# A change to a kernel

A Trainium2 kernel in Tile. Each change is traced through the code before it is run; then its result is given, and at the end why.

## The inputs

From the reference program:

~~~python
D_MODEL = 1024
BATCH = 1
SEQ = 2048
DEPTH = 1
CHUNK = 64
MIX_WIDTH = D_MODEL
POOL_WIDTH = MIX_WIDTH // 2
POOL_WINDOWS = (2, 4, 8, 16)
POOL_GROUPS = len(POOL_WINDOWS)
POOL_GROUP_DIM = POOL_WIDTH // POOL_GROUPS
DN_WIDTH = MIX_WIDTH - POOL_WIDTH
DN_HEADS = 4
DN_HEAD_DIM = DN_WIDTH // DN_HEADS
CONV_K = 4
IN_COLS = POOL_WIDTH + 4 * DN_WIDTH + 2 * DN_HEADS
MEM_LEN = 256
XA_HEADS = 4
XA_HEAD_DIM = D_MODEL // XA_HEADS
D_FF = 4 * D_MODEL
EPS = 1e-6
kernel_name = "hymba_pool_gdn_memxattn_layer"
_drawn_inputs = setup_inputs
def setup_inputs(seed: int = 0) -> dict:
    key = jax.random.key(seed)
    ks = jax.random.split(key, 24)
    def nrm(k, shape, scale):
        return jax.random.normal(k, shape, jnp.float32) * scale
    def gain(k, shape):
        return 1.0 + 0.05 * jax.random.normal(k, shape, jnp.float32)
    L = DEPTH
    return {
        "x": nrm(ks[0], (BATCH, SEQ, D_MODEL), 1.0),
        "mem": nrm(ks[1], (BATCH, MEM_LEN, D_MODEL), 1.0),
        "norm_mix_g": gain(ks[2], (L, D_MODEL)),
        "w_in": nrm(ks[3], (L, D_MODEL, IN_COLS), D_MODEL ** -0.5),
        "w_pool": nrm(ks[4], (L, POOL_GROUPS, POOL_GROUP_DIM, POOL_GROUP_DIM), POOL_GROUP_DIM ** -0.5),
        "pool_scale": gain(ks[5], (L, POOL_WIDTH)),
        "conv_w": nrm(ks[6], (L, CONV_K, 3 * DN_WIDTH), CONV_K ** -0.5),
        "a_log": jnp.log(jax.random.uniform(ks[7], (L, DN_HEADS), jnp.float32, 1.0, 16.0)),
        "dt_bias": 0.5 + 0.1 * jax.random.normal(ks[8], (L, DN_HEADS), jnp.float32),
        "dn_out_norm_g": gain(ks[9], (L, DN_HEAD_DIM)),
        "w_out": nrm(ks[10], (L, MIX_WIDTH, D_MODEL), MIX_WIDTH ** -0.5),
        "norm_xattn_g": gain(ks[11], (L, D_MODEL)),
        "mem_norm_g": gain(ks[12], (L, D_MODEL)),
        "w_xq": nrm(ks[13], (L, D_MODEL, D_MODEL), D_MODEL ** -0.5),
        "w_xk": nrm(ks[14], (L, D_MODEL, D_MODEL), D_MODEL ** -0.5),
        "w_xv": nrm(ks[15], (L, D_MODEL, D_MODEL), D_MODEL ** -0.5),
        "w_xo": nrm(ks[16], (L, D_MODEL, D_MODEL), D_MODEL ** -0.5),
        "norm_mlp_g": gain(ks[17], (L, D_MODEL)),
        "w_up": nrm(ks[18], (L, D_MODEL, D_FF), D_MODEL ** -0.5),
        "w_down": nrm(ks[19], (L, D_FF, D_MODEL), D_FF ** -0.5),
        "final_norm_g": gain(ks[20], (D_MODEL,)),
    }
def setup_inputs(seed=0):
    import zlib
    import numpy as np
    out = dict(_drawn_inputs(seed))
    spreads = {}
    factors = {'dt_bias': 8.0,
     'dn_out_norm_g': 3.243,
     'norm_xattn_g': 8.0,
     'mem_norm_g': 8.0,
     'norm_mlp_g': 6.526}
    for name, (base, spread) in spreads.items():
        noise = np.random.default_rng([zlib.crc32(name.encode()), seed]).standard_normal(out[name].shape)
        drawn = base * np.exp(spread * noise) if base else spread * noise
        out[name] = __import__('jax').numpy.asarray(drawn.astype(out[name].dtype))
    for name, factor in factors.items():
        out[name] = (out[name] * factor).astype(out[name].dtype)
    return out
~~~

## The kernel

This version passes the check below. Parts that the changes do not touch are left out, as marked.

~~~python
from contextlib import ExitStack
import concourse.bass as bass
import concourse.tile as tile
from concourse import bass_utils, mybir
from concourse.masks import make_identity
from concourse._compat import with_exitstack
F32 = mybir.dt.float32
F32R = mybir.dt.float32r
BF16 = mybir.dt.bfloat16
AF = mybir.ActivationFunctionType
ALU = mybir.AluOpType
P = 128
S = 2048
D = 1024
DFF = 4096
MEM = 256
H = 4
TB = 512
NB = S // TB
NT = TB // P
KC = D // P
EPS = 1e-6
WINDOWS = (2, 4, 8, 16)
C_U, C_Q, C_K, C_V, C_Z = 0, 512, 1024, 1536, 2048
SW = 1056
G1, K1, K2, Q1, V1, HN, VO, TS, ND, PD = 3, 3, 2, 4, 5, (17, 17, 17, 16), 4, 0, 3, 1
@with_exitstack
def hymba_layer(ctx: ExitStack, tc: tile.TileContext, x, mem, norm_mix_g, w_in, w_pool, pool_scale, conv_w,
                a_log, dt_bias, dn_out_norm_g, w_out, norm_xattn_g, mem_norm_g, w_xq, w_xk, w_xv, w_xo,
                norm_mlp_g, w_up, w_down, final_norm_g, out):
    nc = tc.nc
    x, mem, out = x[0], mem[0], out[0]
    w_in, w_pool, conv_w, w_out = w_in[0], w_pool[0], conv_w[0], w_out[0]
    w_xq, w_xk, w_xv, w_xo, w_up, w_down = w_xq[0], w_xk[0], w_xv[0], w_xo[0], w_up[0], w_down[0]
    const = ctx.enter_context(tc.tile_pool(name="const", bufs=1))
    wp = ctx.enter_context(tc.tile_pool(name="wp", bufs=3))
    sm = ctx.enter_context(tc.tile_pool(name="sm", bufs=2))
    dram = ctx.enter_context(tc.tile_pool(name="dram", bufs=1, space=bass.MemoryType.DRAM))
    ps_acc = ctx.enter_context(tc.tile_pool(name="ps_acc", bufs=4, space=bass.MemoryType.PSUM))
    ps_tr = ctx.enter_context(tc.tile_pool(name="ps_tr", bufs=2, space=bass.MemoryType.PSUM))
    ps_dl = ctx.enter_context(tc.tile_pool(name="ps_dl", bufs=2, space=bass.MemoryType.PSUM))
    yT_d = [dram.tile([D, TB], F32, tag=f"yT_d{i}", name=f"yT_d{i}") for i in range(NB)]
    wop_d = dram.tile([TB, D], F32, tag="wop_d", name="wop_d")
    wqk_d = dram.tile([D, D], F32, tag="wqk_d", name="wqk_d")
# ... lines 45 to 50 stand in the diff
        return ps_tr.tile([P, 512], F32, tag="tr", name=nm)
    def dl_tile(nm):
        return ps_dl.tile([P, 512], F32, tag="dl", name=nm)
    ident = const.tile([P, P], F32, tag="ident", name="ident")
    make_identity(nc, ident)
    ones = const.tile([P, P], F32, tag="ones", name="ones")
    nc.vector.memset(ones, 1.0)
    mhalf = const.tile([P, 16], F32, tag="mhalf", name="mhalf")
    nc.vector.memset(mhalf, -0.5)
    def wsplit(src, a, n, nm):
        raw = wp.tile([P, SW], F32, tag="w32", name=f"ws_{nm}")[:, :a * n]
        nc.sync.dma_start(raw.rearrange("p (a n) -> p a n", a=a), src)
        hi = wp.tile([P, SW], F32R, tag="whi", name=f"wh_{nm}")[:, :a * n]
        lo = wp.tile([P, SW], F32R, tag="wlo", name=f"wl_{nm}")[:, :a * n]
        split_ps(hi, lo, raw)
        return hi.rearrange("p (a n) -> p a n", a=a), lo.rearrange("p (a n) -> p a n", a=a)
    def split_ps(hi, lo, ps, gain=None):
        if gain is None:
            nc.scalar.copy(hi, ps)
            nc.vector.tensor_tensor(lo, ps, hi.bitcast(F32), ALU.subtract)
        else:
            nc.scalar.activation(hi, ps, AF.Copy, scale=gain)
            nc.vector.scalar_tensor_tensor(lo, ps, gain, hi.bitcast(F32), ALU.mult, ALU.subtract)
    def mm3(ps, lh, ll, rh, rl, first, last):
        nc.tensor.matmul(ps, lhsT=lh, rhs=rh, start=first, stop=False)
        nc.tensor.matmul(ps, lhsT=lh, rhs=rl, start=False, stop=False)
        nc.tensor.matmul(ps, lhsT=ll, rhs=rh, start=False, stop=last)
    def powmh(dst, src, add):
        nc.scalar.activation(dst, src, AF.Copy, bias=add)
        nc.gpsimd.tensor_tensor(dst, dst, mhalf[:, :dst.shape[-1]], ALU.pow)
    def rms_scale(dst, src, nm):
        ss = sm.tile([P, 1], F32, tag="ss", name=f"ss_{nm}", bufs=4)
        nc.scalar.activation(dst, src, AF.Square, scale=1.0 / 32, accum_out=ss)
        rs = sm.tile([P, 1], F32, tag="rs", name=f"rs_{nm}", bufs=4)
# ... lines 85 to 91 stand in the diff
    with ExitStack() as actx:
        dp = actx.enter_context(tc.tile_pool(name="dp", bufs=1))
        d2 = actx.enter_context(tc.tile_pool(name="d2", bufs=2))
        def transposed_operand(src_tiles, ntok, gain, nm):
            res = []
            per = 512 // ntok
            for d0 in range(0, KC, per):
                hi = hp.tile([P, 512], F32R, tag="hhi", name=f"hhi_{nm}_{d0}")
                lo = hp.tile([P, 512], F32R, tag="hlo", name=f"hlo_{nm}_{d0}")
                for dd in range(per):
                    d = d0 + dd
                    pt = tr_tile(f"ptr_{nm}_{d}")
                    for t, st in enumerate(src_tiles):
                        nc.tensor.transpose(pt[:, t * P:(t + 1) * P], st[:, d * P:(d + 1) * P], ident)
                    sl = slice(dd * ntok, (dd + 1) * ntok)
                    split_ps(hi[:, sl], lo[:, sl], pt[:, :ntok], gain[:, d:d + 1])
                    res.append((hi[:, sl], lo[:, sl]))
            return res
        threads = []
        def step():
            for th in list(threads):
                try:
                    next(th)
                except StopIteration:
                    threads.remove(th)
# ... lines 117 to 119 left out
        def hold(n):
            for _ in range(n):
                yield
        class Blk:
            pass
        def x_load(b):
            bk = Blk()
            bk.xts = []
            for t in range(NT):
                xt = xp.tile([P, D], F32, tag="xt", name=f"xt_{b}_{t}")
                nc.sync.dma_start(xt, x[b * TB + t * P:b * TB + (t + 1) * P, :])
                jk = d2.tile([P, D], BF16, tag="jk", name=f"jk_{b}_{t}", bufs=1)
                rs = rms_scale(jk, xt, f"x{b}_{t}")
# ... lines 133 to 139 stand in the diff
        nc.tensor.transpose(gps[:, :KC], gst, ident[:KC, :KC])
# ... lines 141 to 161 stand in the diff
        Dm = dp.tile([P, 16, P], F32, tag="Dm", name="Dm")
        nc.vector.memset(Dm, 0.0)
        halo = dp.tile([P, 12, 3], F32, tag="halo", name="halo")
        nc.vector.memset(halo, 0.0)
        uhalo = dp.tile([P, 4, 15], F32, tag="uhalo", name="uhalo")
        nc.vector.memset(uhalo, 0.0)
        VR = 77
        vec = const.tile([P, VR], F32, tag="vec", name="vec")
        g_xat, g_mem, g_mlp = vec[:, 0:8], vec[:, 8:16], vec[:, 16:24]
        g_psc, g_dn = vec[:, 24:28], vec[:, 28:29]
        g_cv = vec[:, 29:77].rearrange("p (j c) -> p j c", j=4)
# ... lines 173 to 179 stand in the diff
                r0 += n
            nc.sync.dma_start(vst[r0:r0 + 48, :], conv_w.rearrange("j (c p) -> (j c) p", p=P))
            nc.sync.dma_start(dtb, dt_bias.partition_broadcast(P))
            nc.sync.dma_start(nega, a_log.partition_broadcast(P))
            vps = tr_tile("vps")
            nc.tensor.transpose(vps[:, :VR], vst, ident[:VR, :VR])
            nc.vector.tensor_copy(vec, vps[:, :VR])
            nc.scalar.activation(nega, nega, AF.Exp)
            nc.vector.tensor_scalar_mul(nega, nega, -1.0)
        def proj_tm(b, bk, c0, n, done):
            if b == 0 and n == 264:
                ws = ws0
            else:
                ws = [wsplit(w_in_v[:, 4 * i:4 * i + 4, c0:c0 + n], 4, n, f"in{b}_{c0}_{i}") for i in range(2)]
            for t in range(NT):
                ps = acc_tile(f"ptm{b}_{c0}_{t}")
                for k in range(KC):
                    wh, wl = ws[k // 4]
                    mm3(ps[:, :n], bk.hn[k][0][:, t * P:(t + 1) * P], bk.hn[k][1][:, t * P:(t + 1) * P],
                        wh[:, k % 4, :], wl[:, k % 4, :], k == 0, k == KC - 1)
                done(t, ps)
                yield
        def proj_cm(b, bk, c0, done):
            for cc in range(0, 512, 256):
                ws = [wsplit(w_in_v[:, 4 * i:4 * i + 4, c0 + cc:c0 + cc + 256], 4, 256, f"in{b}_{c0 + cc}_{i}")
                      for i in range(2)]
                for c in range(2):
                    ps = acc_tile(f"pcm{b}_{c0 + cc}_{c}")
                    for k in range(KC):
                        wh, wl = ws[k // 4]
# ... lines 210 to 275 left out
            raw = cvp.tile([P, 527], F32, tag="raw", name=f"raw_{b}_{ch}")
# ... lines 277 to 466 left out
        def y_tile(b, bk, t):
# ... lines 468 to 485 left out
            py = tr_tile(f"py_{b}_{t}")
            for h in range(H):
                nc.tensor.transpose(py[:, h * P:(h + 1) * P], zt[t][:, h, :], ident)
            yst = d2.tile([P, H, P], F32, tag="wv", name=f"yst_{b}_{t}")
            nc.scalar.activation(yst, py.rearrange("p (h c) -> p h c", h=H), AF.Copy, scale=g_dn)
            nc.scalar.dma_start(yT_d[b][TB:D, t * P:(t + 1) * P].rearrange("(h p) s -> p h s", p=P), yst)
        def pool_group(b, g, ps):
            w = WINDOWS[g]
            raw = cvp.tile([P, 527], F32, tag="raw", name=f"rawu_{b}_{g}")
            nc.gpsimd.tensor_copy(raw[:, 0:15], uhalo[:, g, :])
            nc.scalar.copy(raw[:, 15:527], ps)
            if b < NB - 1:
                nc.gpsimd.tensor_copy(uhalo[:, g, :], raw[:, 512:527])
            cur, sh, off = raw, 1, 0
            while sh < w:
                nxt = cvp.tile([P, 527], F32, tag="cac" if sh in (1, 4) else "sT", name=f"pl_{b}_{g}_{sh}")
                off += sh
                nc.gpsimd.tensor_tensor(nxt[:, off:527], cur[:, off:527], cur[:, off - sh:527 - sh], ALU.add)
                cur, sh = nxt, sh * 2
            po = cvp.tile([P, 527], F32, tag="cac", name=f"po_{b}_{g}")
            nc.vector.scalar_tensor_tensor(po[:, 0:512], cur[:, 15:527], 1.0 / w, raw[:, 15:527],
                                           ALU.mult, ALU.subtract)
            if b == 0:
                nc.vector.tensor_tensor(po[:, 0:w], cur[:, 15:15 + w], invc[:, 0:w], ALU.mult)
                nc.vector.tensor_tensor(po[:, 0:w], po[:, 0:w], raw[:, 15:15 + w], ALU.subtract)
            nc.gpsimd.dma_start(yT_d[b][g * P:(g + 1) * P, :], po[:, 0:512])
        hcnt = [0]
        def ht(nm):
            hcnt[0] ^= 1
# ... lines 515 to 525 stand in the diff
            yield
            for g in range(4):
                wpT = nxt
                if g < 3:
                    nxt = transposed(g + 1)
                for hf in range(2):
                    wo = ht(f"wo_{g}_{hf}")
                    nc.sync.dma_start(wo, w_out[g * P:(g + 1) * P, hf * 512:(hf + 1) * 512])
                    wn = ht(f"wn_{g}_{hf}")
                    pw = acc_tile(f"pw_{g}_{hf}")
                    nc.tensor.matmul(pw, lhsT=wpT, rhs=wo, start=True, stop=True)
                    nc.scalar.copy(wn, pw)
                    nc.scalar.dma_start(wop_d[g * P:(g + 1) * P, hf * 512:(hf + 1) * 512], wn)
                yield
        def mem_proj(wsrc, dst, nm):
            mts = []
            for t in range(2):
                ss = sm.tile([P, 2], F32, tag="ss2", name=f"ss2_{nm}_{t}")
                halves = []
                for i in range(2):
                    mt = ht(f"mt_{nm}_{t}_{i}")
                    nc.sync.dma_start(mt, mem[t * P:(t + 1) * P, i * 512:(i + 1) * 512])
                    jk = d2.tile([P, 512], BF16, tag="jk", name=f"jkm_{nm}_{t}_{i}", bufs=1)
                    nc.scalar.activation(jk, mt, AF.Square, scale=1.0 / 32, accum_out=ss[:, i:i + 1])
                    halves.append(mt)
                rs = sm.tile([P, 1], F32, tag="rs", name=f"rsm_{nm}_{t}", bufs=4)
                nc.gpsimd.tensor_tensor(rs, ss[:, 0:1], ss[:, 1:2], ALU.add)
                powmh(rs, rs, EPS)
                for mt in halves:
                    nc.vector.tensor_scalar_mul(mt, mt, rs)
# ... lines 556 to 559 left out
                hi = hp.tile([P, 512], F32R, tag="hhi", name=f"mhi_{nm}_{d0}")
                lo = hp.tile([P, 512], F32R, tag="hlo", name=f"mlo_{nm}_{d0}")
# ... lines 562 to 591 left out
                hi = hp.tile([P, 512], F32R, tag="hhi", name=f"{nm}hi_{i}")
                lo = hp.tile([P, 512], F32R, tag="hlo", name=f"{nm}lo_{i}")
# ... lines 594 to 600 left out
            def prep(h):
                qs = []
                for i in range(4):
                    q_ = ht(f"wq_{h}_{i}").rearrange("p (k e) -> p k e", k=2)
                    nc.sync.dma_start(q_, wq_v[:, 2 * i:2 * i + 2, h * 256:(h + 1) * 256])
                    qs.append(q_)
                wqT = []
                for e in range(2):
                    hi = wp.tile([P, SW], F32R, tag="whi", name=f"wqh_{h}_{e}")
                    lo = wp.tile([P, SW], F32R, tag="wlo", name=f"wql_{h}_{e}")
                    for i in range(2):
                        pt = tr_tile(f"pwq_{h}_{e}_{i}")
                        for k in range(4):
                            nc.tensor.transpose(pt[:, k * P:(k + 1) * P],
                                                qs[2 * i + k // 2][:, k % 2, e * P:(e + 1) * P], ident)
                        split_ps(hi[:, i * 512:(i + 1) * 512], lo[:, i * 512:(i + 1) * 512], pt)
                    wqT.append((hi, lo))
                return wqT
# ... lines 619 to 651 left out
        for b in range(NB):
# ... lines 653 to 690 left out
            else:
# ... lines 692 to 694 left out
                opp = rctx.enter_context(tc.tile_pool(name="opp", bufs=8, side="right", reuse_waits="tile"))
        def op_tile(b, nm):
            pool = opp if b % 2 == 0 else hp
            return (pool.tile([P, TB], F32R, tag="hhi", name=f"{nm}h"),
                    pool.tile([P, TB], F32R, tag="hlo", name=f"{nm}l"))
        def gemm_tm(op, wsrc, nk, evac, nm, split_end=False):
            for hf in range(2):
                pss = [acc_tile(f"{nm}a{hf}_{t}") for t in range(NT)]
                def part(t, k2, wh, wl):
                    for kk in range(2):
                        k = k2 + kk
                        oh, ol = op[k]
                        mm3(pss[t], oh[:, t * P:(t + 1) * P], ol[:, t * P:(t + 1) * P], wh[:, kk, :], wl[:, kk, :],
                            k == 0, k == nk - 1)
                end = nk - 4 if split_end and hf == 1 else nk
                for k2 in range(0, end, 2):
                    wh, wl = wsplit(wsrc(k2, hf), 2, 512, f"{nm}{hf}_{k2}")
                    for t in range(NT):
                        part(t, k2, wh, wl)
                    yield
                ws = [wsplit(wsrc(k2, hf), 2, 512, f"{nm}{hf}_{k2}") for k2 in range(end, nk, 2)]
                for t in range(NT):
                    for i, (wh, wl) in enumerate(ws):
                        part(t, end + 2 * i, wh, wl)
                    evac(t, hf, pss[t])
        def row_pair(w):
            v = w.rearrange("(k p) c -> p k c", p=P)
            return lambda k2, hf: v[:, k2:k2 + 2, hf * 512:(hf + 1) * 512]
        def norm_T(b, gain, key):
            hs, nm = st[b]["h"], f"{key}{b}"
            ts = []
            for t in range(NT):
                hn_ = bp["tp"].tile([P, D], F32, tag="hn", name=f"hn{nm}_{t}", bufs=4)
                rs = rms_scale(hn_, hs[t], f"{nm}_{t}")
                nc.vector.tensor_scalar_mul(hn_, hs[t], rs)
                ts.append(hn_)
            res = st[b][key] = []
            yield from hold(ND)
            for d in range(KC):
                hi, lo = op_tile(b, f"{nm}_{d}")
                pt = tr_tile(f"pn{nm}_{d}")
                for t in range(NT):
                    nc.tensor.transpose(pt[:, t * P:(t + 1) * P], ts[t][:, d * P:(d + 1) * P], ident)
                split_ps(hi, lo, pt, gain[:, d:d + 1])
# ... lines 739 to 744 stand in the diff
        wqk_r, vwo_r, wdn_r = row_pair(wqk_d), row_pair(vwo_d), row_pair(w_down)
        wup_v = w_up.rearrange("(k p) c -> p k c", p=P)
        def stage_out(b):
            ops = []
            for k2 in range(0, KC, 2):
                for i in range(2):
# ... lines 751 to 757 stand in the diff
                    ops.append((hi, lo))
                yield
            def load_h():
                if "h" not in st[b]:
                    hs = [bp["hpl"].tile([P, D], F32, tag="h", name=f"h{b}_{t}") for t in range(NT)]
                    parts = ((nc.sync, 0, 512), (nc.gpsimd, 512, D)) if b == 0 else ((nc.gpsimd, 0, D),)
                    for eng, c0, c1 in parts:
                        for t in range(NT):
                            eng.dma_start(hs[t][:, c0:c1], x[b * TB + t * P:b * TB + (t + 1) * P, c0:c1])
                    st[b]["h"] = hs
                return st[b]["h"]
            if "hpl" in bp:
                load_h()
            def evac(t, hf, ps):
                hs = load_h()
                sl = slice(hf * 512, (hf + 1) * 512)
                nc.vector.tensor_tensor(hs[t][:, sl], ps, hs[t][:, sl], ALU.add)
# ... lines 775 to 789 stand in the diff
                nc.vector.tensor_reduce(mx, psv, mybir.AxisListType.X, ALU.max)
                nc.vector.tensor_scalar_mul(mx, mx, -0.0625)
                sx = sm.tile([P, 2], F32, tag="sx", name=f"sx{b}_{t}_{hf}", bufs=4)
                for i in range(2):
                    nc.scalar.activation(pr[:, i, :], psv[:, i, :], AF.Exp, bias=mx[:, i:i + 1],
                                         scale=0.0625, accum_out=sx[:, i:i + 1])
                nc.vector.reciprocal(sx, sx)
                for i in range(2):
                    nc.vector.tensor_scalar_mul(pr[:, i, :], pr[:, i, :], sx[:, i:i + 1])
            yield from gemm_tm(st[b]["q"], wqk_r, KC, evac, f"s{b}")
        def stage_pt(b):
            prs = st[b]["pr"]
            pT = st[b]["pT"] = []
            yield from hold(PD)
            for c in range(KC):
                hi, lo = op_tile(b, f"p{b}_{c}")
                pt = tr_tile(f"pp{b}_{c}")
                for t in range(NT):
                    nc.tensor.transpose(pt[:, t * P:(t + 1) * P],
                                        prs[c // 4][t][:, c // 2 % 2, c % 2 * P:c % 2 * P + P], ident)
                split_ps(hi, lo, pt)
                pT.append((hi, lo))
                if c % 2 == 1:
                    yield
        def stage_pv(b):
            hs = st[b]["h"]
            def evac(t, hf, ps):
# ... lines 817 to 875 stand in the diff
            if n >= VO:
                next(first)
        for _ in range(4):
            if threads:
                next(first)
                step()
                for _ in range(TS):
# ... lines 883 to 916 stand in the diff
_OUTS = [((1, S, D), 'float32')]
def kernel(**inputs):
    import numpy as _np
    import concourse.bacc as _bacc
    import concourse.tile as _tile
    from concourse import mybir as _mybir
    from concourse.bass_utils import run_bass_kernel_spmd as _run
    nc = _bacc.Bacc("TRN2", target_bir_lowering=False, num_devices=1)
    arrays, args = {}, []
    for name in _INS:
        a = _np.ascontiguousarray(inputs[name])
        arrays[f"in_{name}_dram"] = a
        args.append(nc.dram_tensor(f"in_{name}_dram", a.shape, _mybir.dt.from_np(a.dtype), kind="ExternalInput").ap())
    for i, (shape, dtype) in enumerate(_OUTS):
        dt = _mybir.dt.from_np(_np.dtype(dtype))
        args.append(nc.dram_tensor(f"out_{i}_dram", shape, dt, kind="ExternalOutput").ap())
# ... lines 933 to 937 left out
~~~

## The check

Each version is built for the chip and then run in the instruction-level simulator with its race detector on. The run must end, and the outputs must be finite and agree with the reference within bounds. A version can fail by a data race, a semaphore race, a deadlock, NaN or inf, wrong values, a read of memory that it has not written, or a refusal by the build. The simulator fills memory that was never written with NaN and refuses most reads of bytes that still belong to an earlier tile. Tile gives a tile its slot at its first write; tiles of one tag take their slots in the order in which the code first writes them, while other ready work may be reordered; a deadlock over slots is found when the kernel is built. The race detector takes semaphore waits and drains, with what follows from them, as order. Queue order serves between TensorE's matmuls and transposes, except in the row-tile case below; on another engine it does not order a compute instruction's write after an earlier compute instruction's read, whatever the distance. It also counts as data races, when nothing orders them, two engines on one PSUM bank and 32-partition quadrant, reads included; two matmuls from different row tiles of one tiling mode into one bank and quadrant; and two Pool instructions in which different Q7 cores both read or both write the same 16 partitions, the cores being counted from each operand's start partition. A wait on an engine's compute instruction covers its earlier compute instructions. Most reads of SBUF or PSUM bytes last written under another tensor's name are refused, padding included.

## Change 1, to the kernel above

~~~diff
--- before.py
+++ after.py
@@ -45,6 +45,10 @@
     vwo_d = dram.tile([D, D], F32, tag="vwo_d", name="vwo_d")
     kTm_d = dram.tile([D, MEM], F32, tag="kTm_d", name="kTm_d")
     vTm_d = dram.tile([D, MEM], F32, tag="vTm_d", name="vTm_d")
+    h_d = [dram.tile([TB, D], F32, tag=f"h_d{i}", name=f"h_d{i}") for i in range(NB)]
+    n3_d = [dram.tile([D, TB], F32, tag=f"n3_d{i}", name=f"n3_d{i}") for i in range(NB)]
+    nT_d = [dram.tile([7, 2, P, 2048], F32, tag=f"nT_d{i}", name=f"nT_d{i}") for i in range(NB // 2)]
+    wdT_d = [dram.tile([7, 2, P, 2048], F32, tag=f"wdT_d{i}", name=f"wdT_d{i}") for i in range(DFF // D)]
     def acc_tile(nm):
         return ps_acc.tile([P, 512], F32, tag="acc", name=nm)
     def tr_tile(nm):
@@ -85,7 +89,8 @@
         powmh(rs, ss, EPS)
         return rs
     w_in_v = w_in.rearrange("(k p) c -> p k c", p=P)
-    hp = ctx.enter_context(tc.tile_pool(name="hp", bufs=8, side="right"))
+    hctx = ctx.enter_context(ExitStack())
+    hp = hctx.enter_context(tc.tile_pool(name="hp", bufs=8, side="right"))
     rctx = ctx.enter_context(ExitStack())
     xp = rctx.enter_context(tc.tile_pool(name="xp", bufs=4, side="right"))
     cvp = rctx.enter_context(tc.tile_pool(name="cvp", bufs=2, side="right"))
@@ -133,7 +138,7 @@
                 nc.vector.tensor_scalar_mul(xt, xt, rs)
                 bk.xts.append(xt)
             return bk
-        gst = sm.tile([P, P], F32, tag="wpT", name="gst")[:KC, :]
+        gst = dp.tile([P, P], F32, tag="wpT", name="gst", bufs=2)[:KC, :]
         nc.scalar.dma_start(gst, norm_mix_g.rearrange("o (k p) -> (o k) p", p=P))
         nxt_blk = x_load(0)
         gps = tr_tile("gps")
@@ -141,21 +146,21 @@
         g_mix = const.tile([P, KC], F32, tag="g_mix", name="g_mix")
         nc.vector.tensor_copy(g_mix, gps[:, :KC])
         ws0 = [wsplit(w_in_v[:, 4 * i:4 * i + 4, C_Z + 256:C_Z + 520], 4, 264, f"in0_{C_Z + 256}_{i}") for i in range(2)]
-        inc4 = const.tile([P, H, P], F32, tag="inc4", name="inc4")
+        inc4 = dp.tile([P, H, P], F32, tag="inc4", name="inc4")
         nc.gpsimd.memset(inc4, 1.0)
         nc.gpsimd.affine_select(out=inc4, in_=inc4, pattern=[[0, H], [1, P]], base=0, channel_multiplier=-1,
                                 compare_op=ALU.is_ge, fill=0.0)
-        gt = const.tile([P, P], F32, tag="gt", name="gt")
+        gt = dp.tile([P, P], F32, tag="gt", name="gt")
         nc.gpsimd.memset(gt, 1.0)
         nc.gpsimd.affine_select(out=gt, in_=gt, pattern=[[-1, P]], base=-1, channel_multiplier=1,
                                 compare_op=ALU.is_ge, fill=0.0)
-        gtr = const.tile([P, P], F32R, tag="gtr", name="gtr")
+        gtr = dp.tile([P, P], F32R, tag="gtr", name="gtr")
         nc.gpsimd.tensor_copy(gtr, gt)
-        offm = const.tile([P, P], F32, tag="offm", name="offm")
+        offm = dp.tile([P, P], F32, tag="offm", name="offm")
         nc.vector.memset(offm, 1.0)
         for q4 in range(4):
             nc.vector.memset(offm[32 * q4:32 * q4 + 32, 32 * q4:32 * q4 + 32], 0.0)
-        invc = const.tile([P, 16], F32, tag="invc", name="invc")
+        invc = dp.tile([P, 16], F32, tag="invc", name="invc")
         for j in range(16):
             nc.vector.memset(invc[:, j:j + 1], 1.0 / (j + 1))
         Sst = dp.tile([P, H, P], F32, tag="Sst", name="Sst")
@@ -173,7 +178,7 @@
         dtb = const.tile([P, H], F32, tag="dtb", name="dtb")
         nega = const.tile([P, H], F32, tag="nega", name="nega")
         def load_consts():
-            vst = sm.tile([P, P], F32, tag="wpl", name="vst")[:VR, :]
+            vst = dp.tile([P, P], F32, tag="wpl", name="vst", bufs=2)[:VR, :]
             r0 = 0
             for src, n in ((norm_xattn_g, 8), (mem_norm_g, 8), (norm_mlp_g, 8), (pool_scale, 4), (dn_out_norm_g, 1)):
                 nc.sync.dma_start(vst[r0:r0 + n, :], src.rearrange("o (k p) -> (o k) p", p=P))
@@ -515,11 +520,11 @@
             return hp.tile([P, 512], F32, tag="hhi" if hcnt[0] else "hlo", name=nm)
         def w_pool_out():
             def transposed(g):
-                wpl = sm.tile([P, P], F32, tag="wpl", name=f"wpl_{g}")
+                wpl = dp.tile([P, P], F32, tag="wpl", name=f"wpl_{g}", bufs=2)
                 nc.sync.dma_start(wpl, w_pool[g])
                 pwt = tr_tile(f"pwt_{g}")
                 nc.tensor.transpose(pwt[:, :P], wpl, ident)
-                wpT = sm.tile([P, P], F32, tag="wpT", name=f"wpT_{g}")
+                wpT = dp.tile([P, P], F32, tag="wpT", name=f"wpT_{g}", bufs=2)
                 nc.scalar.activation(wpT, pwt[:, :P], AF.Copy, scale=g_psc[:, g:g + 1])
                 return wpT
             nxt = transposed(0)
@@ -739,6 +744,49 @@
                 res.append((hi, lo))
                 if d % 2 == 1:
                     yield
+        def norm_raw(b):
+            hs, nm = st[b]["h"], f"m{b}"
+            ts = []
+            for t in range(NT):
+                hn_ = bp["tp"].tile([P, D], F32, tag="hn", name=f"hn{nm}_{t}", bufs=4)
+                rs = rms_scale(hn_, hs[t], f"{nm}_{t}")
+                nc.vector.tensor_scalar_mul(hn_, hs[t], rs)
+                ts.append(hn_)
+                nc.sync.dma_start(h_d[b][t * P:(t + 1) * P, :], hs[t])
+            yield from hold(ND)
+            for d in range(KC):
+                pt = tr_tile(f"pn{nm}_{d}")
+                for t in range(NT):
+                    nc.tensor.transpose(pt[:, t * P:(t + 1) * P], ts[t][:, d * P:(d + 1) * P], ident)
+                nr = bp["apl"].tile([P, TB], F32, tag="lo" if b % 2 else "hi", name=f"nr{b}_{d}")
+                nc.scalar.activation(nr, pt, AF.Copy, scale=g_mlp[:, d:d + 1])
+                nc.sync.dma_start(n3_d[b][d * P:(d + 1) * P, :], nr)
+                if d % 2 == 1:
+                    yield
+        def combos(srcs, dst, nm):
+            for c in range(4):
+                y11, y12, y21, y22 = [bp["prp"].tile([P, TB], F32, tag="pw", name=f"pw_{nm}_{c}_{i}", bufs=7)
+                                      for i in range(4)]
+                for t_, (kh, nh) in ((y11, (0, 0)), (y12, (0, 1)), (y21, (1, 0)), (y22, (1, 1))):
+                    nc.sync.dma_start(t_, srcs(kh * 4 + c, nh))
+                t1, t2, t4 = [bp["prp"].tile([P, TB], F32, tag="pw", name=f"pt_{nm}_{c}_{i}", bufs=7) for i in range(3)]
+                nc.gpsimd.tensor_tensor(t1, y12, y11, ALU.subtract)
+                nc.gpsimd.tensor_tensor(t2, y22, t1, ALU.subtract)
+                nc.gpsimd.tensor_tensor(t4, y21, t2, ALU.subtract)
+                nc.gpsimd.tensor_tensor(y12, y22, y12, ALU.subtract)
+                sl = slice(c % 2 * TB, c % 2 * TB + TB)
+                sh = slice(1024 + c % 2 * TB, 1024 + c % 2 * TB + TB)
+                for j, t_ in ((1, y11), (2, y21), (3, y22), (5, t1), (6, t2), (7, y12), (4, t4)):
+                    hi = bp["prp"].tile([P, TB], F32R, tag="ph", name=f"ph_{nm}_{c}_{j}", bufs=3)
+                    nc.scalar.copy(hi, t_)
+                    nc.vector.tensor_tensor(t_, t_, hi.bitcast(F32), ALU.subtract)
+                    nc.sync.dma_start(dst[j - 1, c // 2, :, sl], hi.bitcast(F32))
+                    nc.sync.dma_start(dst[j - 1, c // 2, :, sh], t_)
+                yield
+        def combos_n3(sb):
+            return combos(lambda k, nh: n3_d[2 * sb + nh][k * P:(k + 1) * P, :], nT_d[sb], f"n{sb}")
+        def combos_wd(g):
+            return combos(lambda k, nh: w_down[g * D + k * P:g * D + (k + 1) * P, nh * TB:(nh + 1) * TB], wdT_d[g], f"w{g}")
         st = [dict() for _ in range(NB)]
         bp = {}
         wop_v, wor_v = row_pair(wop_d), row_pair(w_out)
@@ -751,7 +799,7 @@
                     if b == 0:
                         raw = ht(f"ys_{b}_{k2 + i}")
                     else:
-                        raw = bp["apl"].tile([P, TB], F32, tag="hi", name=f"ys_{b}_{k2 + i}")
+                        raw = bp["apl"].tile([P, TB], F32, tag="lo" if b % 2 else "hi", name=f"ys_{b}_{k2 + i}")
                     (nc.gpsimd if b == 0 else nc.sync).dma_start(raw, yT_d[b][(k2 + i) * P:(k2 + i + 1) * P, :])
                     hi, lo = op_tile(b, f"y{b}_{k2 + i}")
                     split_ps(hi, lo, raw)
@@ -775,15 +823,9 @@
             yield from gemm_tm(ops, lambda k2, hf: wop_v(k2, hf) if k2 < 4 else wor_v(k2, hf), KC, evac, f"o{b}")
         def stage_sc(b):
             prs = st[b]["pr"] = [[None] * NT for _ in range(2)]
-            whole = [None] * NT
             def evac(t, hf, ps):
                 psv = ps.rearrange("p (h m) -> p h m", h=2)
-                if b < 2:
-                    pr = bp["apl"].tile([P, TB], F32, tag="lo" if b else "hi", name=f"pr{b}_{t}_{hf}")
-                else:
-                    if hf == 0:
-                        whole[t] = bp["tp"].tile([P, D], F32, tag="hn", name=f"pr{b}_{t}", bufs=4)
-                    pr = whole[t][:, hf * TB:(hf + 1) * TB]
+                pr = bp["apl"].tile([P, TB], F32, tag="lo" if b % 2 else "hi", name=f"pr{b}_{t}_{hf}")
                 pr = pr.rearrange("p (h m) -> p h m", h=2)
                 prs[hf][t] = pr
                 mx = sm.tile([P, 2], F32, tag="mx", name=f"mx{b}_{t}_{hf}", bufs=4)
@@ -817,59 +859,6 @@
                 sl = slice(hf * 512, (hf + 1) * 512)
                 nc.vector.tensor_tensor(hs[t][:, sl], ps, hs[t][:, sl], ALU.add)
             yield from gemm_tm(st[b]["pT"], vwo_r, KC, evac, f"v{b}")
-        def stage_mlp(b, qt):
-            n3, hs = st[b]["m"], st[b]["h"]
-            aT = []
-            for f2 in range(qt * 8, qt * 8 + 8, 2):
-                ws = [wsplit(wup_v[:, 4 * i:4 * i + 4, f2 * P:(f2 + 2) * P], 4, 256, f"up{b}_{f2}_{i}") for i in range(2)]
-                for ff in range(2):
-                    ps = dl_tile(f"pup{b}_{f2}_{ff}")
-                    for k in range(KC):
-                        wh, wl = ws[k // 4]
-                        mm3(ps, wh[:, k % 4, ff * P:(ff + 1) * P], wl[:, k % 4, ff * P:(ff + 1) * P],
-                            n3[k][0], n3[k][1], k == 0, k == KC - 1)
-                    r_ = bp["tp"].tile([P, TB], F32, tag="r", name=f"r{b}_{f2}_{ff}")
-                    nc.scalar.activation(r_, ps, AF.Relu)
-                    nc.vector.tensor_tensor(r_, r_, r_, ALU.mult)
-                    hi = bp["apl"].tile([P, TB], F32R, tag="hi", name=f"ah{b}_{f2}_{ff}")
-                    lo = bp["apl"].tile([P, TB], F32R, tag="lo", name=f"al{b}_{f2}_{ff}")
-                    split_ps(hi, lo, r_)
-                    aT.append((hi, lo))
-                    yield
-            def evac(t, hf, ps):
-                sl = slice(hf * 512, (hf + 1) * 512)
-                nc.vector.tensor_tensor(hs[t][:, sl], ps, hs[t][:, sl], ALU.add)
-            half = [None] * NT
-            def finish(t):
-                ss, o_ = half[t]
-                rows = out[b * TB + t * P:b * TB + (t + 1) * P, :]
-                nc.scalar.activation(o_[:, :512], o_[:, :512], AF.Copy, scale=ss)
-                nc.sync.dma_start(rows[:, :512], o_[:, :512])
-                nc.vector.scalar_tensor_tensor(o_[:, 512:], hs[t][:, 512:], ss, gfin[:, 512:], ALU.mult, ALU.mult)
-                nc.sync.dma_start(rows[:, 512:], o_[:, 512:])
-            def fin_evac(t, hf, ps):
-                evac(t, hf, ps)
-                sl = slice(hf * 512, (hf + 1) * 512)
-                if hf == 0:
-                    o_ = bp["tp"].tile([P, D], F32, tag="hn", name=f"of{b}_{t}", bufs=4)
-                    s0 = sm.tile([P, 1], F32, tag="fs", name=f"fs{b}_{t}", bufs=4)
-                    nc.scalar.activation(o_[:, 512:], hs[t][:, sl], AF.Square, scale=1.0 / 32, accum_out=s0)
-                    nc.gpsimd.tensor_scalar_add(s0, s0, EPS)
-                    nc.vector.tensor_tensor(o_[:, sl], hs[t][:, sl], gfin[:, sl], ALU.mult)
-                    half[t] = (s0, o_)
-                    return
-                s0, o_ = half[t]
-                ss = sm.tile([P, 1], F32, tag="ss", name=f"fr{b}_{t}", bufs=4)
-                nc.scalar.activation(o_[:, sl], hs[t][:, sl], AF.Square, scale=1.0 / 32, accum_out=ss)
-                nc.vector.tensor_tensor(ss, ss, s0, ALU.add)
-                nc.gpsimd.tensor_tensor(ss, ss, mhalf[:, :1], ALU.pow)
-                half[t] = (ss, o_)
-                if t > 0:
-                    finish(t - 1)
-                if t == NT - 1:
-                    finish(t)
-            yield from gemm_tm(aT, lambda k2, hf: wdn_r(qt * 8 + k2, hf), 8, fin_evac if qt == 3 else evac, f"d{b}_{qt}",
-                               split_end=b == NB - 1 and qt == 3)
         first = stage_out(0)
         for n, _ in enumerate(mem_vo()):
             step()
@@ -883,34 +872,188 @@
                     step()
         while threads:
             step()
-    for nm, nb_ in (("hpl", 8), ("tp", 2), ("apl", 10), ("gfp", 1)):
-        bp[nm] = ctx.enter_context(tc.tile_pool(name=nm, bufs=nb_, reuse_waits="tile"))
-    def run(main, side=iter(())):
+    bp["hpl"] = ctx.enter_context(tc.tile_pool(name="hpl", bufs=8, reuse_waits="tile"))
+    bctx = ctx.enter_context(ExitStack())
+    for nm, nb_ in (("tp", 4), ("apl", 8), ("prp", 7)):
+        bp[nm] = bctx.enter_context(tc.tile_pool(name=nm, bufs=nb_, reuse_waits="tile"))
+    def run(main, *sides):
         for _ in main:
-            next(side, None)
-        for _ in side:
-            pass
-    gfin = bp["gfp"].tile([P, D], F32, tag="gfin", name="gfin")
-    nc.gpsimd.dma_start(gfin, final_norm_g.partition_broadcast(P))
+            for sd in sides:
+                next(sd, None)
+        for sd in sides[:1]:
+            for _ in sd:
+                pass
+    def chain_of(*gens):
+        for g_ in gens:
+            yield from g_
+    bg = chain_of(combos_wd(0), combos_wd(1), combos_wd(2), combos_wd(3), combos_n3(0))
+    def slow():
+        while True:
+            for _ in range(3):
+                yield
+            next(bg, None)
+    bgs = slow()
     run(first)
-    run(stage_out(1), norm_T(0, g_xat, "q"))
-    run(stage_sc(0), norm_T(1, g_xat, "q"))
-    run(stage_sc(1), stage_pt(0))
-    run(stage_pv(0), stage_pt(1))
-    run(stage_pv(1), norm_T(0, g_mlp, "m"))
-    for b in range(NB):
-        nb = b + 1 if b + 1 < NB else None
-        mid = nb and b > 0
-        run(stage_mlp(b, 0))
-        if mid:
-            run(stage_out(nb))
-        run(stage_mlp(b, 1), norm_T(nb, g_xat, "q") if mid else iter(()))
-        if mid:
-            run(stage_sc(nb))
-        run(stage_mlp(b, 2), stage_pt(nb) if mid else iter(()))
-        if mid:
-            run(stage_pv(nb))
-        run(stage_mlp(b, 3), norm_T(nb, g_mlp, "m") if nb else iter(()))
+    run(stage_out(1), norm_T(0, g_xat, "q"), bgs)
+    run(stage_sc(0), norm_T(1, g_xat, "q"), bgs)
+    run(stage_sc(1), stage_pt(0), bgs)
+    run(stage_pv(0), stage_pt(1), bgs)
+    run(stage_pv(1), norm_raw(0), bgs)
+    run(stage_out(2), norm_raw(1), bgs)
+    run(stage_out(3), norm_T(2, g_xat, "q"), bgs)
+    run(stage_sc(2), norm_T(3, g_xat, "q"), bgs)
+    run(stage_sc(3), stage_pt(2), bgs)
+    run(stage_pv(2), stage_pt(3), bgs)
+    run(stage_pv(3), norm_raw(2), bgs)
+    for _ in bg:
+        pass
+    for _ in norm_raw(3):
+        pass
+    for _ in combos_n3(1):
+        pass
+    bctx.close()
+    rctx.close()
+    hctx.close()
+    ap_ = ctx.enter_context(tc.tile_pool(name="ap", bufs=10, reuse_waits="tile"))
+    wx = ctx.enter_context(tc.tile_pool(name="wx", bufs=3, reuse_waits="tile"))
+    gfp = ctx.enter_context(tc.tile_pool(name="gfp", bufs=1, reuse_waits="tile"))
+    win = [ctx.enter_context(tc.tile_pool(name=f"win{i}", bufs=2, side="right", reuse_waits="tile")) for i in range(2)]
+    gfin = gfp.tile([P, D], F32, tag="gfin", name="gfin")
+    nc.sync.dma_start(gfin, final_norm_g.partition_broadcast(P))
+    ORDER = (1, 2, 6, 7, 5, 4, 3)
+    steps = [(sb, g, kind, j) for sb in range(NB // 2) for g in range(DFF // D) for kind in ("u", "d") for j in ORDER]
+    mac = {}
+    def macro(n):
+        return mac.setdefault(steps[n][:3], {})
+    def wtile(pool, tag, nm, dt=F32, **kw):
+        return pool.tile([P, 1024], dt, tag=tag, name=nm, **kw)
+    nraw = [0]
+    def loads(n):
+        sb, g, kind, j = steps[n]
+        m, nm = macro(n), f"{n}"
+        if kind == "u" and j in (1, 2, 6):
+            for q in {1: ("11",), 2: ("12",), 6: ("21", "22")}[j]:
+                k0, f0 = (4 if q[1] == "2" else 0), g * D + (TB if q[0] == "2" else 0)
+                m[q] = []
+                for i in range(2):
+                    tag = ("w32", "whi", "wlo", "wx")[nraw[0] % 4]
+                    nraw[0] += 1
+                    t_ = (wx if tag == "wx" else wp).tile([P, SW if tag != "wx" else 1024], F32, tag=tag,
+                                                         name=f"x{q}_{nm}_{i}")[:, :1024]
+                    nc.sync.dma_start(t_.rearrange("p (k f) -> p k f", k=2), wup_v[:, k0 + 2 * i:k0 + 2 * i + 2, f0:f0 + TB])
+                    m[q].append(t_)
+        src = nT_d[sb] if kind == "u" else wdT_d[g]
+        T = m.setdefault("T", {})[j] = []
+        for i in range(2):
+            th = wtile(win[n % 2], "th", f"th_{nm}_{i}", F32R)
+            tl = wtile(win[n % 2], "tl", f"tl_{nm}_{i}", F32R)
+            nc.sync.dma_start(th.bitcast(F32), src[j - 1, i, :, :1024])
+            nc.sync.dma_start(tl.bitcast(F32), src[j - 1, i, :, 1024:])
+            T.append((th, tl))
+    def prep(n):
+        sb, g, kind, j = steps[n]
+        m, nm = macro(n), f"{n}"
+        if kind == "d" and j == 1:
+            up = mac[(sb, g, "u")]
+            m["11"], m["12"], m["21"], m["22"] = up["c11"], up["c21"], up["c12"], up["c22"]
+        eng = nc.gpsimd if kind == "u" else nc.vector
+        if j == 6:
+            m["N"] = []
+            for i in range(2):
+                if kind == "u":
+                    n_ = wx.tile([P, 1024], F32, tag="wn", name=f"n_{nm}_{i}", bufs=2)
+                else:
+                    n_ = wtile(ap_, "a", f"n_{nm}_{i}")
+                m["N"].append(n_)
+                eng.tensor_tensor(n_, m["21"][i], m["22"][i], ALU.add)
+            for i in range(2):
+                eng.tensor_tensor(m["21"][i], m["11"][i], m["21"][i], ALU.subtract)
+                eng.tensor_tensor(m["11"][i], m["N"][i], m["11"][i], ALU.subtract)
+        if j == 7:
+            for i in range(2):
+                eng.tensor_tensor(m["12"][i], m["12"][i], m["11"][i], ALU.subtract)
+        raw = m[{1: "11", 2: "12", 6: "11", 7: "21", 5: "N", 4: "22", 3: "12"}[j]]
+        S = m.setdefault("S", {})[j] = []
+        for i in range(2):
+            sh = wtile(win[n % 2], "sh", f"sh_{nm}_{i}", F32R)
+            sl = wtile(win[n % 2], "sl", f"sl_{nm}_{i}", F32R)
+            split_ps(sh, sl, raw[i])
+            S.append((sh, sl))
+    def h_load(sb):
+        hs = []
+        for b in (2 * sb, 2 * sb + 1):
+            for t in range(NT):
+                h_ = bp["hpl"].tile([P, D], F32, tag="h", name=f"hm{b}_{t}")
+                nc.sync.dma_start(h_, h_d[b][t * P:(t + 1) * P, :])
+                hs.append(h_)
+        return hs
+    def finish(sb, t, h_):
+        jk = gfp.tile([P, D], BF16, tag="fj", name=f"fj{sb}_{t}")
+        rs = rms_scale(jk, h_, f"f{sb}_{t}")
+        nc.vector.scalar_tensor_tensor(h_, h_, rs, gfin, ALU.mult, ALU.mult)
+        nc.sync.dma_start(out[sb * D + t * P:sb * D + (t + 1) * P, :], h_)
+    hcur = [None]
+    def matmuls(n):
+        sb, g, kind, j = steps[n]
+        m, nm = macro(n), f"{n}"
+        if kind == "d" and g == 0 and j == 1:
+            hcur[0] = h_load(sb)
+        S, T = m["S"].pop(j), m["T"].pop(j)
+        alpha = j in (1, 6, 7, 4)
+        key = "A" if alpha else "B"
+        first = j in (1, 2, 5)
+        last = j in (4, 2, 3)
+        if first:
+            if alpha:
+                m[key] = [acc_tile(f"A{nm}_{t}") for t in range(4)]
+            else:
+                m[key] = [(tr_tile if t < 2 else dl_tile)(f"B{nm}_{t}") for t in range(4)]
+        for t in range(4):
+            ps = m[key][t]
+            for c in range(4):
+                sh, sl = S[c // 2]
+                th, tl = T[c // 2]
+                a0, b0 = c % 2 * TB + t * P, c % 2 * TB
+                for i_, (l_, r_) in enumerate(((sh, th), (sh, tl), (sl, th))):
+                    nc.tensor.matmul(ps, lhsT=l_[:, a0:a0 + P], rhs=r_[:, b0:b0 + TB],
+                                     start=first and c == 0 and i_ == 0, stop=last and c == 3 and i_ == 2,
+                                     skip_group_check=True)
+            (evac_up if kind == "u" else evac_down)(n, j, t, ps)
+    def evac_up(n, j, t, ps):
+        m, nm = macro(n), f"{n}"
+        q = {1: "c11", 2: "c11", 6: "c12", 7: "c22", 5: "c22", 4: "c21", 3: "c12"}[j]
+        if t == 0 and q not in m:
+            m[q] = [wtile(ap_, "a", f"{q}_{nm}_{i}") for i in range(2)]
+        whole = m[q][t // 2]
+        o_ = whole[:, t % 2 * TB:t % 2 * TB + TB]
+        if j in (1, 6, 7):
+            nc.scalar.copy(o_, ps)
+        elif j == 4:
+            nc.scalar.activation(o_, ps, AF.Relu)
+            if t % 2 == 1:
+                nc.vector.tensor_tensor(whole, whole, whole, ALU.mult)
+        else:
+            nc.vector.tensor_tensor(o_, ps, o_, ALU.add)
+            if t % 2 == 1:
+                nc.vector.scalar_tensor_tensor(whole, whole, 0.0, whole, ALU.max, ALU.mult)
+    def evac_down(n, j, t, ps):
+        sb, g, kind, _ = steps[n]
+        hs = hcur[0]
+        r, c0 = {1: (0, 0), 2: (0, 0), 6: (0, 1), 7: (4, 1), 5: (4, 1), 4: (4, 0), 3: (0, 1)}[j]
+        h_ = hs[r + t]
+        sl = slice(c0 * TB, c0 * TB + TB)
+        nc.vector.tensor_tensor(h_[:, sl], ps, h_[:, sl], ALU.add)
+        if g == DFF // D - 1 and j in (4, 3):
+            finish(sb, r + t, h_)
+    loads(0)
+    loads(1)
+    prep(0)
+    for n in range(len(steps)):
+        if n + 2 < len(steps):
+            loads(n + 2)
+        if n + 1 < len(steps):
+            prep(n + 1)
+        matmuls(n)
 _INS = ['x', 'mem', 'norm_mix_g', 'w_in', 'w_pool', 'pool_scale', 'conv_w', 'a_log', 'dt_bias', 'dn_out_norm_g',
         'w_out', 'norm_xattn_g', 'mem_norm_g', 'w_xq', 'w_xk', 'w_xv', 'w_xo', 'norm_mlp_g', 'w_up', 'w_down',
         'final_norm_g']
~~~

### Trace

1. Hunks in order.
 - DRAM tiles `h_d`, `n3_d`, `nT_d`, `wdT_d` are added.
 - `hp` moves into its own stack `hctx`.
 - `gst`, `inc4`, `gt`, `gtr`, `offm`, `invc`, `vst`, `wpl`, `wpT` move from `const`/`sm` to `dp`.
 - `norm_raw`, `combos`, `combos_n3`, `combos_wd` are added, with tags `pw` (7) and `ph` (3).
 - `stage_out` and `stage_sc` take `apl` tag "hi" or "lo" by block parity.
 - `stage_mlp` is removed.
 - The driver gets new pools, a background generator, then a two-superblock MLP of seven products per macro (`ap`, `wx`, `gfp`, `win0/1`, all eight PSUM banks).

2. Moved constants. `dp` is opened before `gst`. The printed reads include `invc` in `pool_group`, `wpT` in `w_pool_out` and `vst` in `load_consts`, all inside the `with ExitStack() as actx` body. No printed line after that body names them. The other uses of `inc4`, `gt`, `offm` are in lines left out.

3. Space in the middle phase, per partition.
 - `wp` 9×4224 = 38016; `hpl` 32768; `tp` 16384; `apl` 32768; `prp` 14336+6144 = 20480; `hp` and `opp` 65536. The sum is 205952.
 - Known const tiles add about 1504 and the printed `sm` tags several hundred. The limit is about 208 KiB, so the margin is under 5 KiB and part of `sm` is unseen.
 - By difference: before, `hpl`+`tp`+`apl`+`gfp` = 32768+20480+40960+4096 = 98304; now with `prp` 102400, so +4096. Leaving `const` and `sm`: 2048+3×512+64+4×512 = 5696. The net, with the 4×32 bytes of the removed `sm` tag `fs`, is 1728 bytes less than a version that built.
 - While `dp` lives, the same bytes only change pool.

4. Space in the last phase: 38016 + 32768 + `ap` 40960 + `wx` 12288+8192 + `gfp` 6144 + `win` 2×2×4×4096 = 65536. The sum, 203904, is below step 3's.
 `bctx` is the top of the left side; `rctx` closes before `hctx` on the right, so stack order holds. The new pools carry `reuse_waits="tile"`.

5. Does `combos_n3(0)` read `n3_d[1]` before `norm_raw(1)` writes it?
 - `slow` yields three times, then steps `bg`, so `bg` steps on calls 4, 7, 10, …; the k-th falls on call 3k+1. Sixteen steps serve the four `combos_wd`; the first n3 step is the 17th, call 52.
 - Main yields: `stage_out` 4+8 = 12, the others 8. Calls through `stage_pv(1)`: 12+8+8+8+8 = 44. So call 52 is the 8th yield of `stage_out(2)`.
 - `norm_raw(1)` is that run's first side. Calls 1 to 3 are norms and `hold(3)`; calls 4 to 7 write d = 0,1 to 6,7. All eight rows are emitted by call 7, one yield earlier. `n3_d[0]` finished in the preceding run.
 - The remaining n3 steps come later, and `for _ in bg` drains what is left. The margin is one call, but it is sufficient and deterministic.

6. Slots in the middle phase.
 - `apl`: "lo" raw1 (8), "hi" pr0 (8), "lo" pr1, "hi" nr0, then "hi" raw2 beside "lo" nr1, "lo" raw3, "hi" pr2, "lo" pr3, "hi" nr2, "lo" nr3. Each group of eight follows the emitted readers of the earlier group of that tag.
 - `hpl`: block 2 needs block 0's slots; `norm_raw(0)` is drained as `sides[0]` of the run before. Block 3 needs block 1's, drained with `stage_out(2)`.
 - `op_tile`: even and odd blocks alternate `opp` and `hp`; out2 takes `opp` after pv0, out3 takes `hp` after pv1.
 - `pw`: each c makes exactly seven tiles, all released by its own splits and stores. `ph` rotates over three.

7. Are the h rows final when saved? `norm_raw(b)` always starts in a run after `stage_pv(b)`: 0 beside pv1, 1 beside out2, 2 beside pv3, 3 at the end. The store `h_d[b][...], hs[t]` therefore holds the residual after attention.

8. Algebra of `combos`. t1 = B12−B11, t2 = B22−t1, t4 = B21−t2 (a negated T4), and y12 becomes B22−B12 after t1 has read it. Every index 1 to 7 is stored, c//2 gives i in 0,1, and hi/lo fill columns 0–1023 and 1024–2047. `loads` reads exactly those, so no byte of `nT_d` or `wdT_d` goes unwritten.

9. `prep`. At j=6: N = A21+A22, then "21" = A11−A21 while "11" is still original, then "11" = N−A11. At j=7: "12" = A12−S2. The order 1,2,6,7,5,4,3 splits the originals of "11" and "12" before they change.
 For "u", `q[0]` picks the F half and `q[1]` the K half. For "d", A12 is `c21` (F half 1, token half 0), which is the transposed block wanted.

10. `matmuls` and evacuation. A accumulates P1, +P6, +P7, +P4'; B is P2, then P5, then P5+P3.
 - `c11` = P1+P2; `c12` = (P1+P6)+(P5+P3); `c22` = (P1+P6+P7)+P5; `c21` = P1+P6+P7+P4'. These are the four correct blocks.
 - ReLU-square comes after each final value: j=2, 5, 3 on `whole` at odd t, j=4 directly.
 - `evac_down` sends the same sums to rows and columns (0,0), (0,1), (4,1), (4,0). `finish` at j=4 follows j=5, and at j=3 both top blocks are complete.

11. PSUM. A uses four `acc` banks, B two `tr` and two `dl`. `start` is set once per bank, on c=0 and the first of the three products for j in 1, 2, 5. A is read part-way through its group; the PSUM page of the Trainium skill permits a synchronised mid-group read. The next matmul into that bank follows through the tracked dependency.

12. Does `loads(n+2)` deadlock? It asks for `th` and `tl` in `win[n % 2]`, where two slots are filled by step n, and it stands before `matmuls(n)`.
 At n=0, th_2 waits for th_0's release, whose readers come later in the code. `matmuls(0)` needs th_0, sh_0 and PSUM, none behind th_2, and other ready work may pass it. `prep(1)` uses `win1`; `prep(n+1)` needs sh of step n−1, whose matmuls stand earlier. At n=7, `h_load` waits only on old h tiles. No cycle forms.

13. `ap` slots. Eight c tiles plus two N tiles in "d" make ten. N is first written in `prep(9)`, at iteration 8, when eight are live. The next c11 is written in `matmuls(14)`, while the last c reader, `prep(13)`, is emitted at iteration 12. Keys: `prep(7)` at iteration 6 needs `c21`, created in `matmuls(5)`.
 Raw tiles use two of each four tags per macro; `wn` holds two.

14. Legality. Gpsimd operands are all SBUF from partition 0. DMAs into F32R tiles go through `bitcast(F32)`, so no cast occurs on the sync queue. Whether the builder wants an F32R operand produced by a rounding instruction, the Trainium skill does not say; hi was rounded by `nc.scalar.copy` before storing, and lo loses only bits far below the bound. `skip_group_check` is likewise an argument not described.

15. Weighing. No printed line gives a fault. The riskiest new access is the read of `n3_d[1]` by `combos_n3(0)`, closed by `next(sd, None)` visiting `norm_raw(1)` seven times before call 52. The early `loads(n+2)` comes next. Residual risk is a builder rule on DMA-filled F32R operands. The forecast is a pass.

Verdict before the run: it passes the check (chance of passing: 77 in 100).

### Result

The version passed the check. It also gave the right result on a Trainium2 chip.

## Why change 1 passed

A near version produced NaN or inf:

~~~text
NonfiniteError: n3_d0_88 has 65536 nan elements, 100%
~~~

From that version to this one:

~~~diff
--- before.py
+++ after.py
@@ -755,10 +755,9 @@
                 nc.sync.dma_start(h_d[b][t * P:(t + 1) * P, :], hs[t])
             yield from hold(ND)
-            pool = opp if b % 2 == 0 else hp
             for d in range(KC):
                 pt = tr_tile(f"pn{nm}_{d}")
                 for t in range(NT):
                     nc.tensor.transpose(pt[:, t * P:(t + 1) * P], ts[t][:, d * P:(d + 1) * P], ident)
-                nr = pool.tile([P, TB], F32, tag="hhi" if d % 2 else "hlo", name=f"nr{b}_{d}")
+                nr = bp["apl"].tile([P, TB], F32, tag="lo" if b % 2 else "hi", name=f"nr{b}_{d}")
                 nc.scalar.activation(nr, pt, AF.Copy, scale=g_mlp[:, d:d + 1])
                 nc.sync.dma_start(n3_d[b][d * P:(d + 1) * P, :], nr)
@@ -888,5 +887,5 @@
         for g_ in gens:
             yield from g_
-    bg = chain_of(combos_wd(0), combos_wd(1), combos_n3(0), combos_wd(2), combos_wd(3))
+    bg = chain_of(combos_wd(0), combos_wd(1), combos_wd(2), combos_wd(3), combos_n3(0))
     def slow():
         while True:
~~~

The place most easily broken is the read of `n3_d` by `combos_n3(0)`. A DRAM read emitted before the matching write has no earlier writer to wait for, so emission order must put the producer first; that follows from the code.

In the passing version the four `combos_wd` generators come first in `bg = chain_of(...)` and take 16 background steps. `slow` steps `bg` on calls 4, 7, 10 and so on, so the first n3 step is the 17th, on call 52. `norm_raw(0)` runs on calls 37 to 44 beside `stage_pv(1)`. `norm_raw(1)` starts at call 45 beside `stage_out(2)` and has emitted all eight row blocks by call 51.

The near version put `combos_n3(0)` third. Its first step was then the 9th, on call 28, the last yield of `stage_sc(1)`, before `norm_raw(0)` had begun. The message fits: `n3_d0` has 65536 NaN elements, 100%, and 65536 is one 128 by 512 row block, wholly unwritten, as `srcs` reads it.

The near diff also moves `nr` to another pool. That move does not alter when the rows are written.

The trace in hindsight. The forecast was right. Step 5 decided it: 44 calls before `stage_out(2)`, first n3 step at call 52, `norm_raw(1)` complete at its seventh call; all recount. Step 2 rested on left-out uses of `inc4`, `gt` and `offm`, step 3 on an unseen part of `sm`, and step 14 left open the DMA-filled F32R operands and `skip_group_check`. The result settles these doubts for this build; the chip run also gave the right result.

To carry over. When background generators are interleaved with producers through a DRAM scratch tile, count the yields and confirm that each row's write is emitted before the first read of it, and recount after any reordering of the chain.
